# A change to a kernel

A Trainium2 kernel in Tile for eight cores. Each change is traced through the code before it is run; then its result is given, and at the end why.

## The inputs

From the reference program:

~~~python
D_MODEL = 2048
BATCH = 1
SEQ = 256
DEPTH = 1
N_META = 16
POOL_WIDTH = D_MODEL
POOL_WINDOWS = (2, 4, 8, 16)
N_POOL_GROUPS = len(POOL_WINDOWS)
POOL_GROUP = POOL_WIDTH // N_POOL_GROUPS
CONV_WIDTH = D_MODEL
CONV_K = 3
N_BRANCHES = 2
FFN_HIDDEN = ((8 * D_MODEL // 3 + 255) // 256) * 256
IN_PROJ_WIDTH = POOL_WIDTH + 3 * CONV_WIDTH + N_BRANCHES * D_MODEL
EPS = 1e-6
kernel_name = "hybrid_pool_shortconv_gated_block"
_drawn_inputs = setup_float32
def setup_float32(seed: int = 0) -> dict:
    key = jax.random.key(0)
    ks = jax.random.split(key, 16)
    f32 = jnp.float32
    nrm = lambda k, shape, scale: jax.random.normal(k, shape, f32) * scale
    return {
        "x": nrm(ks[0], (BATCH, SEQ, D_MODEL), 1.0),
        "meta_tokens": nrm(ks[1], (N_META, D_MODEL), 1.0),
        "norm_mix_g": 1.0 + nrm(ks[2], (D_MODEL,), 0.02),
        "w_in": nrm(ks[3], (D_MODEL, IN_PROJ_WIDTH), D_MODEL ** -0.5),
        "b_gate": nrm(ks[4], (N_BRANCHES * D_MODEL,), 0.02),
        "pool_w": nrm(ks[5], (N_POOL_GROUPS, POOL_GROUP, POOL_GROUP), POOL_GROUP ** -0.5),
        "pool_scale": 1.0 + nrm(ks[6], (POOL_WIDTH,), 0.02),
        "conv_w": nrm(ks[7], (CONV_K, CONV_WIDTH), CONV_K ** -0.5),
        "conv_out_w": nrm(ks[8], (CONV_WIDTH, D_MODEL), CONV_WIDTH ** -0.5),
        "w_o": nrm(ks[9], (D_MODEL, D_MODEL), D_MODEL ** -0.5),
        "norm_ffn_g": 1.0 + nrm(ks[10], (D_MODEL,), 0.02),
        "w_gate_up": nrm(ks[11], (D_MODEL, 2 * FFN_HIDDEN), D_MODEL ** -0.5),
        "w_down": nrm(ks[12], (FFN_HIDDEN, D_MODEL), FFN_HIDDEN ** -0.5),
        "norm_final_g": 1.0 + nrm(ks[13], (D_MODEL,), 0.02),
    }
def setup_float32(seed=0):
    import zlib
    import numpy as np
    out = dict(_drawn_inputs(seed))
    spreads = {}
    factors = {'norm_mix_g': 2.862,
     'b_gate': 8.0,
     'pool_scale': 26.689,
     'norm_ffn_g': 14.405,
     'norm_final_g': 7.683}
    for name, (base, spread) in spreads.items():
        noise = np.random.default_rng([zlib.crc32(name.encode()), seed]).standard_normal(out[name].shape)
        drawn = base * np.exp(spread * noise) if base else spread * noise
        out[name] = __import__('jax').numpy.asarray(drawn.astype(out[name].dtype))
    for name, factor in factors.items():
        out[name] = (out[name] * factor).astype(out[name].dtype)
    return out
def setup_inputs():
    return {k: jnp.asarray(v).astype(jnp.bfloat16) for k, v in setup_float32(0).items()}
~~~

## The kernel

This version passes the check below.

~~~python
import numpy as np
import concourse.bass as bass
from concourse import mybir
from concourse.replica_groups import get_cc_xor_peer_info
BF = mybir.dt.bfloat16
F32 = mybir.dt.float32
ALU = mybir.AluOpType
ACTF = mybir.ActivationFunctionType
ENG = mybir.EngineType
D = 2048
L = 256
NM = 16
T = L + NM
KT = D // 128
H = 5632
HC = H // 8
EPS = 1e-6
GATE_FEED, MIX_FEED, H_FEED = (0, 1), (0, 1), (1, 3)
WB = 192
GROUPS = [list(range(8))]
def input_shard_spec():
    eight = ("core_a", "core_b", "hbm")
    return {
        "pool_w": (("core_a", "core_b"), None, "hbm"),
        "pool_scale": (eight,),
        "conv_w": (None, eight),
        "conv_out_w": (None, eight),
        "w_o": (None, eight),
        "norm_ffn_g": (eight,),
        "w_down": (None, eight),
        "norm_final_g": (eight,),
    }
def window_table():
    t = np.zeros((8, 128, 4), np.float32)
    for core in range(8):
        w = 2 << (core // 2)
        t[core, :, 0] = w >= 4
        t[core, :, 1] = w >= 8
        t[core, :, 2] = w >= 16
        t[core, :, 3] = 1.0 / w
    return t.reshape(8 * 128, 4)
def kernel(tc, ins, outs):
    nc = tc.nc
    out = outs[0]
    x = ins["x"][0]
    meta = ins["meta_tokens"]
    w_in, w_gu, w_dn = ins["w_in"], ins["w_gate_up"], ins["w_down"]
    win_dram = nc.inline_tensor(window_table(), name="window_tab")
    with (
        tc.sbuf_pool(name="sb", bufs=1) as sb,
        tc.psum_pool(name="ps", bufs=8) as ps,
        tc.manual_schedule(
            engines={ENG.PE, ENG.SP, ENG.Activation, ENG.DVE, ENG.Pool}
        ),
    ):
        V, S, P = nc.vector, nc.scalar, nc.gpsimd
        TT = V.tensor_tensor
        STT = V.scalar_tensor_tensor
        def acc(shape, dtype=F32):
            return ps.tile(shape, dtype, name="acc", tag="acc")
        def sbt(shape, dtype, name, tag=None, bufs=None):
            kw = {}
            if tag:
                kw["tag"] = tag
            if bufs:
                kw["bufs"] = bufs
            return sb.tile(shape, dtype, name=name, **kw)
        def mm(o, lhsT, rhs, start, stop):
            return nc.tensor.matmul(o, lhsT=lhsT, rhs=rhs, start=start, stop=stop)
        def bcast(cc, sem, dst, src):
            inc = cc.remote_dma_broadcast_einops(
                dst, src, remote_sem=sem, repeat="R p f -> S p R f"
            )
            cc.wait_inc(sem, inc, acquire=[dst])
        def bcast_parts(cc, sem, parts, sem2=None):
            total = 0
            for i, (dst, make) in enumerate(parts):
                src = make()
                if sem2 is not None and i == 0:
                    bcast(cc, sem2, dst, src)
                    continue
                total += cc.remote_dma_broadcast_einops(
                    dst, src, remote_sem=sem, repeat="R p f -> S p R f"
                )
            cc.wait_inc(sem, total, acquire=[dst for dst, _ in parts[sem2 is not None :]])
        queue = []
        def hold(d, until):
            tc.add_manual_dep(
                d.ins, until.ins.name,
                mybir.DependencyInfo(mybir.DependencyClass.Sync, mybir.DependencyReason.DATA),
                reason="pace the DMA queue",
            )
        def feed(n, after=None):
            for _ in range(min(n, len(queue))):
                d = queue.pop(0)()
                if after is not None:
                    hold(d, after)
                    after = None
        def put(dst, src):
            queue.append(lambda: nc.sync.dma_start(out=dst, in_=src))
        xn = sbt([128, 2, D], BF, "xn", tag="xn", bufs=1)
        mn = sbt([16, D], BF, "mn")
        msq = sbt([128, KT, NM], F32, "msq")
        msum = sbt([128, NM], F32, "msum")
        ident32 = sbt([128, 128], F32, "ident32")
        ident = sbt([128, 128], BF, "ident")
        ones32 = sbt([128, 128], F32, "ones32")
        ones1 = sbt([128, 1], BF, "ones1")
        gmn = sbt([16, 128], BF, "gmn")
        vecn = sbt([14, 128], BF, "vecn")
        gmix = sbt([128, 16], F32, "gmix")
        vec = sbt([128, 14], F32, "vec")
        wintab = sbt([128, 4], F32, "wintab")
        gfin = sbt([128, 256], BF, "gfin")
        xo = sbt([128, 2, 256], BF, "xo")
        xT = sbt([128, KT, T], BF, "xT", tag="xT", bufs=1)
        z_all = sbt([128, 8, 512], BF, "z_all", tag="zp", bufs=2)
        p_peer = sbt([128, 512], BF, "p_peer")
        mix_all = sbt([128, 2, 8, 256], BF, "mix_all")
        q_all = sbt([128, 8, 2], F32, "q_all")
        xv = x.rearrange("(b p) c -> p b c", p=128)
        r128 = lambda ap: ap.rearrange("(k p) -> k p", p=128)
        P.dma_start(out=gmn[:], in_=r128(ins["norm_mix_g"]))
        def load_x(c0, c1):
            nc.sync.dma_start(out=xn[:, :, c0:c1], in_=xv[:, :, c0:c1])
        load_x(0, 256)
        load_x(256, 512)
        load_x(512, 1024)
        load_x(1024, 1536)
        pid = nc.sync.partition_id()
        warm = sbt([128, 512], BF, "warm")
        V.memset(warm[:], 0.0)
        P.memset(ones32[:], 1.0)
        P.affine_select(
            ident32[:], ones32[:], [[-1, 128]], ALU.is_equal, 0.0, base=0, channel_multiplier=1
        )
        P.dma_start(out=mn[:], in_=meta[:, :])
        V.tensor_copy(ident[:], ident32[:])
        P.memset(ones1[:], 1.0)
        P.dma_start(out=vecn[0:2, :], in_=r128(ins["norm_ffn_g"]))
        P.dma_start(out=vecn[2:4, :], in_=r128(ins["pool_scale"]))
        P.dma_start(out=vecn[4:10, :], in_=ins["conv_w"].rearrange("k (c p) -> (k c) p", p=128))
        mhalf = sbt([128, 3], F32, "mhalf")
        V.memset(mhalf[:], -0.5)
        ss = sbt([128, 3], F32, "ss")
        V.memset(ss[:], 1.0)
        dummy = sbt([128, 1], F32, "dummy")
        S.activation(dummy[:], mhalf[:, 0:1], ACTF.Sigmoid)
        wcols = w_in.rearrange("(k p) c -> p k c", p=128)
        w_sec = {}
        def load_k(src, nk, name):
            t = sbt([128, nk, 256], BF, name)
            v = src.rearrange("(k p) c -> p k c", p=128)
            for j in range(0, nk, 4):
                put(t[:, j : j + 4, :], v[:, j : j + 4, :])
            return t
        for s in (0, 3, 2, 1, 4, 5):
            if s == 5:
                wpool = sbt([128, 4, 256], BF, "wpool")
                pv = ins["pool_w"][0].rearrange("(k p) c -> p k c", p=128)
                for j in range(2):
                    k0 = (pid & 1) * 2 if j == 0 else 2 - (pid & 1) * 2
                    k0 = nc.s_assert_within(k0, 0, 2)
                    put(wpool[:, 2 * j : 2 * j + 2, :], pv[:, bass.ds(k0, 2), :])
            t = sbt([128, KT, 256], BF, f"w{s}", tag="wsec", bufs=6)
            for j in range(4):
                ks = slice(j * 4, j * 4 + 4)
                put(t[:, ks, :], wcols[:, ks, bass.ds(pid * 256 + s * D, 256)])
            w_sec[s] = t
        feed(1)
        load_x(1536, 2048)
        feed(3)
        bview = ins["b_gate"].rearrange("(k p) -> k p", p=128)
        nc.sync.dma_start(out=wintab[:], in_=win_dram[bass.ds(pid * 128, 128), :])
        nc.sync.dma_start(out=vecn[10:12, :], in_=bview[bass.ds(pid * 2, 2), :])
        nc.sync.dma_start(out=vecn[12:14, :], in_=bview[bass.ds(pid * 2 + 16, 2), :])
        feed(4)
        wconv = load_k(ins["conv_out_w"], KT, "wconv")
        wo = load_k(ins["w_o"], KT, "wo")
        gcols = w_gu.rearrange("(k p) c -> p k c", p=128)
        CH = [(0, 320), (320, 384)]
        wgu = []
        for c0, cn in CH:
            t = sbt([128, KT, 2 * cn], BF, f"wgu{c0}")
            order = [(j, a, g0) for j in range(0, 16, 4) for a, g0 in ((0, c0), (cn, H + c0))]
            if c0:
                order.sort(key=lambda e: e[1])
            for j, a, g0 in order:
                ks = slice(j, j + 4)
                put(t[:, ks, a : a + cn], gcols[:, ks, bass.ds(pid * HC + g0, cn)])
            wgu.append(t)
        put(gfin[:], ins["norm_final_g"][None, :].to_broadcast([128, 256]))
        dr = w_dn.rearrange("(r h) c -> r h c", h=HC)
        dp = w_dn.rearrange("(r h) c -> h r c", h=HC)
        wd = []
        def queue_down():
            wd.extend(sbt([128, KT, 256], BF, f"wd{j}", tag="wsec", bufs=6) for j in range(3))
            for r in range(8):
                put(
                    wd[0][16 * r : 16 * r + 16, 0:4, :],
                    dr[r, 256:320, :].rearrange("(q c) n -> c q n", c=16),
                )
            for i0, j, k0 in ((0, 0, 4), (128, 1, 0), (320, 1, 8), (448, 2, 0), (576, 2, 8)):
                for r in (0, 4):
                    put(wd[j][:, k0 + r : k0 + r + 4, :], dp[i0 : i0 + 128, r : r + 4, :])
        wps = acc([128, 512])
        for i in range(4):
            mm(wps[:], warm[:, 0:128], warm[:], True, True)
        gps = acc([128, 16], BF)
        mtp = acc([128, KT, NM], BF)
        def evac(k, tp):
            if k % 7 in (1, 3, 5):
                S.activation(xT[:, k, NM:T], tp[:], ACTF.Copy, scale=gmix[:, k : k + 1])
            else:
                V.tensor_scalar(xT[:, k, NM:T], tp[:], gmix[:, k : k + 1], None, ALU.mult)
        def transpose_meta():
            for k in range(KT):
                cs = slice(k * 128, (k + 1) * 128)
                nc.tensor.transpose(mtp[:, k, :], mn[:, cs], ident[0:16, 0:16])
        def evac_meta():
            TT(
                xT[:, :, 0:NM], mtp[:], gmix[:].unsqueeze(2).to_broadcast([128, KT, NM]), ALU.mult
            )
        u_ps = [acc([128, T]) for _ in range(2)]
        u_mm = []
        def u_part(ks):
            for k in ks:
                for c in range(2):
                    u_mm.append(
                        mm(
                            u_ps[c][:], w_sec[0][:, k, c * 128 : c * 128 + 128], xT[:, k, :],
                            k == 0, k == KT - 1,
                        )
                    )
        tps = []
        for k in range(KT):
            tp = acc([128, L], BF)
            cs = slice(k * 128, (k + 1) * 128)
            nc.tensor.transpose(tp[:, 0:128], xn[:, 0, cs], ident[:])
            nc.tensor.transpose(tp[:, 128:L], xn[:, 1, cs], ident[:])
            tps.append(tp)
            if k == 1:
                nc.tensor.transpose(gps[:], gmn[:], ident[0:16, 0:16])
                V.tensor_copy(gmix[:], gps[:])
            if k == 7:
                transpose_meta()
            if k >= 1:
                for n, t in enumerate(tps):
                    evac(k - len(tps) + 1 + n, t)
                tps = []
            if k == 8:
                evac_meta()
            if k == 11:
                u_part(range(0, 4))
        junk = wgu[0][:, 0:4, :].rearrange("p a b -> p (a b)")
        S.activation(msq[:], mtp[:], ACTF.Square)
        S.activation(junk[:, 0:2048], xn[:, 0, :], ACTF.Square, accum_out=ss[:, 0:1])
        junk2 = wgu[1][:, 0:3, :].rearrange("p a b -> p (a b)")[:, 0:2048]
        STT(
            junk2, xn[:, 1, :], 1.0, xn[:, 1, :], ALU.mult, ALU.mult, accum_out=ss[:, 1:2]
        )
        V.tensor_reduce(
            msum[:], msq[:].rearrange("p k t -> p t k"), mybir.AxisListType.X, ALU.add
        )
        pid_p = P.partition_id()
        P.tensor_copy(xo[:], xn[:, :, bass.ds(nc.s_assert_within(pid_p, 0, 7) * 256, 256)])
        def rsqrt_mean(o, ssq, n, name):
            t = sbt([128, n], F32, name)
            V.tensor_scalar(t[:], ssq, 1.0 / D, EPS, ALU.mult, ALU.add)
            P.tensor_tensor(o, t[:], mhalf[:, 0:n], ALU.pow)
        def proj(s, c0, interleave=False):
            w = w_sec[s]
            o = [acc([128, T - c0]) for _ in range(2)]
            order = (
                [(c, k) for k in range(KT) for c in range(2)]
                if interleave
                else [(c, k) for c in range(2) for k in range(KT)]
            )
            ms = [
                mm(o[c][:], w[:, k, c * 128 : c * 128 + 128], xT[:, k, c0:T], k == 0, k == KT - 1)
                for c, k in order
            ]
            return o, ms
        feed(4)
        u_part(range(4, KT))
        feed(4, u_mm[0])
        feed(4, u_mm[-1])
        mps = acc([16, 1])
        mm(mps[:], msum[:], ones32[:, 0:1], True, True)
        V.tensor_copy(ss[0:16, 2:3], mps[:])
        rr = sbt([128, 3], F32, "rr")
        rsqrt_mean(rr[:], ss[:], 3, "ms")
        diag = sbt([128, 3, 128], F32, "diag", tag="diag", bufs=1)
        for b in range(3):
            V.tensor_scalar(diag[:, b, :], ident32[:], rr[:, b : b + 1], None, ALU.mult)
        rbc = sbt([128, T], F32, "rbc")
        rbc2 = sbt([128, T], F32, "rbc2")
        vps = acc([128, 14], BF)
        v_ps = [acc([128, T - 14]) for _ in range(2)]
        v_mm = []
        def v_part(ks):
            for k in ks:
                for c in range(2):
                    v_mm.append(
                        mm(
                            v_ps[c][:], w_sec[3][:, k, c * 128 : c * 128 + 128], xT[:, k, 14:T],
                            k == 0, k == KT - 1,
                        )
                    )
        v_part(range(0, 8))
        nc.tensor.transpose(vps[:], vecn[:], ident[0:14, 0:14])
        rp = acc([128, T])
        mm(rp[:, 0:NM], ones32[:], diag[:, 2, 0:NM], True, True)
        mm(rp[:, NM : NM + 128], ones32[:], diag[:, 0, :], True, True)
        mm(rp[:, NM + 128 : T], ones32[:], diag[:, 1, :], True, True)
        v_part(range(8, 16))
        V.tensor_copy(rbc[:], rp[:])
        V.tensor_copy(vec[:], vps[:])
        TT(rbc2[:], rbc[:], rbc[:], ALU.mult)
        gffn = lambda c: vec[:, c : 1 + c]
        pscale = lambda c: vec[:, 2 + c : 3 + c]
        convw = lambda k, c: vec[:, 4 + 2 * k + c : 5 + 2 * k + c]
        bga = lambda c: vec[:, 10 + c : 11 + c]
        bgb = lambda c: vec[:, 12 + c : 13 + c]
        pooled = sbt([128, 512], BF, "pooled")
        def tmp(n, name):
            return sbt([128, n], F32, name, tag="tmp", bufs=10)
        us = []
        for c in range(2):
            u = tmp(T, f"u{c}")
            TT(u[:], u_ps[c][:], rbc[:], ALU.mult)
            us.append(u)
        av = {(n, c): tmp(T, f"a{n}{c}") for n in (2, 4, 8, 16) for c in range(2)}
        for c in range(2):
            TT(av[2, c][:, 1:T], us[c][:, 1:T], us[c][:, 0 : T - 1], ALU.add)
        for i, n in enumerate((4, 8, 16)):
            d = n // 2
            for c in range(2):
                STT(
                    av[n, c][:, n - 1 : T], av[d, c][:, d - 1 : T - d], wintab[:, i : i + 1],
                    av[d, c][:, n - 1 : T], ALU.mult, ALU.add,
                )
        for c in range(2):
            STT(
                pooled[:, c * 256 : c * 256 + 256], av[16, c][:, NM:T], wintab[:, 3:4],
                us[c][:, NM:T], ALU.mult, ALU.subtract,
            )
        gc_ps, gc_mm = proj(2, 14)
        feed(4, v_mm[-1])
        vr = []
        for c in range(2):
            t = sbt([128, 258], F32, f"vr{c}")
            TT(t[:], v_ps[c][:], rbc2[:, 14:T], ALU.mult)
            vr.append(t)
        h_all = sbt([128, 2, 8, 256], BF, "h_all", tag="xn", bufs=1)
        with tc.collective(
            replica_groups=GROUPS,
            shared_outs=[z_all[:], p_peer[:], mix_all[:], h_all[:], q_all[:]], sems=9,
        ) as cc:
            for arm in tc.SwitchCoreId([ENG.Pool]):
                peer = get_cc_xor_peer_info(arm.logical, 1, node_id_4=arm.node_id_4)
                cc.remote_dma(
                    p_peer[:], pooled[:], remote_sem=cc.sems[0], pid=peer.peer_pid,
                    routing_id=peer.peer_routing_id, dma_engine_mask=peer.peer_dma_mask,
                )
                cc.wait_inc(cc.sems[0], peer.peer_dma_mask.bit_count(), acquire=[p_peer[:]])
            cr = []
            cv = [tmp(258, f"cv{c}") for c in range(2)]
            t0 = [tmp(256, f"cs{c}") for c in range(2)]
            t1 = [tmp(256, f"ct{c}") for c in range(2)]
            t2 = [tmp(256, f"cu{c}") for c in range(2)]
            cr = [sbt([128, 256], F32, f"cw{c}") for c in range(2)]
            for c in range(2):
                TT(cv[c][:], gc_ps[c][:], vr[c][:], ALU.mult)
                V.tensor_scalar(t0[c][:], cv[c][:, 0:256], convw(0, c), None, ALU.mult)
            for c in range(2):
                STT(t1[c][:], cv[c][:, 1:257], convw(1, c), t0[c][:], ALU.mult, ALU.add)
            for c in range(2):
                STT(t2[c][:], cv[c][:, 2:258], convw(2, c), t1[c][:], ALU.mult, ALU.add)
            for c in range(2):
                TT(cr[c][:], t2[c][:], rbc[:, NM:T], ALU.mult)
            gb_ps, gb_mm = proj(1, NM)
            feed(2, gc_mm[-1])
            z = sbt([128, 512], BF, "z")
            zc = lambda c: slice(c * 256, c * 256 + 256)
            def make_z(c):
                z_ops.append(TT(z[:, zc(c)], gb_ps[c][:], cr[c][:], ALU.mult))
                return z[:, zc(c)]
            z_ops = []
            bcast_parts(
                cc, cc.sems[1], [(z_all[:, :, zc(c)], lambda c=c: make_z(c)) for c in range(2)]
            )
            zi = z_ops[-1]
            ta = []
            ga_ps, ga_mm = proj(4, NM)
            feed(4, zi)
            ya = [acc([128, 256]) for _ in range(2)]
            for c in range(2):
                for k in range(4):
                    ymm = mm(
                        ya[c][:], wpool[:, k, c * 128 : c * 128 + 128],
                        (pooled, p_peer)[k // 2][:, (k % 2) * 256 : (k % 2) * 256 + 256], k == 0, k == 3,
                    )
            feed(6, ymm)
            for c in range(2):
                t = tmp(256, f"gal{c}")
                TT(t[:], ga_ps[c][:], rbc[:, NM:T], ALU.mult)
                g = sbt([128, 256], F32, f"ga{c}")
                S.activation(g[:], t[:], ACTF.Sigmoid, bias=bga(c))
                t = sbt([128, 256], F32, f"ta{c}")
                STT(t[:], ya[c][:], pscale(c), g[:], ALU.mult, ALU.mult)
                ta.append(t)
            def gate_b(h):
                hs = slice(NM + h * 128, NM + h * 128 + 128)
                out_ = []
                for c in range(2):
                    o = acc([128, 128])
                    for k in range(KT):
                        gmm = mm(
                            o[:], w_sec[5][:, k, c * 128 : c * 128 + 128], xT[:, k, hs],
                            k == 0, k == KT - 1,
                        )
                    t = tmp(128, f"gbl{h}{c}")
                    TT(t[:], o[:], rbc[:, hs], ALU.mult)
                    g = sbt([128, 128], F32, f"gb{h}{c}")
                    S.activation(g[:], t[:], ACTF.Sigmoid, bias=bgb(c))
                    out_.append(g)
                feed(GATE_FEED[h], gmm)
                return out_
            queue_down()
            mixs = sbt([128, 2, 256], BF, "mixs")
            hsend = sbt([128, 2, 256], BF, "hsend")
            hb = sbt([128, 2, 256], BF, "hb")
            qs = sbt([128, 2], F32, "qs")
            sq = []
            def branches(h, gb):
                hs = slice(h * 128, h * 128 + 128)
                yb = [acc([128, 128]) for _ in range(2)]
                order = [(c, k) for c in range(2) for k in range(KT)]
                if h == 0:
                    order = [(c, k) for k in range(12) for c in range(2)]
                    order += [(c, k) for c in range(2) for k in range(12, KT)]
                for c, k in order:
                    a = (k % 2) * 256 + h * 128
                    mm(
                        yb[c][:], wconv[:, k, c * 128 : c * 128 + 128],
                        z_all[:, k // 2, a : a + 128], k == 0, k == KT - 1,
                    )
                last = []
                def make(c):
                    t = sbt([128, 128], F32, f"tb{h}{c}", tag="tb", bufs=2)
                    TT(t[:], yb[c][:], gb[c][:], ALU.mult)
                    m = mixs[:, h, c * 128 : c * 128 + 128]
                    last.append(TT(m, t[:], ta[c][:, hs], ALU.add))
                    return m
                bcast_parts(
                    cc, cc.sems[2 + h],
                    [
                        (mix_all[:, h, :, c * 128 : c * 128 + 128], lambda c=c: make(c))
                        for c in range(2)
                    ],
                    cc.sems[7] if h else None,
                )
                last = last[-1]
                feed(MIX_FEED[h], last)
            def out_proj(h):
                last = []
                o_ps = [acc([128, 128]) for _ in range(2)]
                for c in range(2):
                    mm(o_ps[c][:], xo[:, h, c * 128 : c * 128 + 128], ident[:], True, False)
                order = [(c, k) for c in range(2) for k in range(KT)]
                if h:
                    order = [(c, k) for k in range(0, KT, 2) for c in range(2)]
                    order += [(c, k) for c in range(2) for k in range(1, KT, 2)]
                for n, (c, k) in enumerate(order):
                    mm(
                        o_ps[c][:], wo[:, k, c * 128 : c * 128 + 128],
                        mix_all[:, h, k // 2, (k % 2) * 128 : (k % 2) * 128 + 128],
                        False, (c, k) == [e for e in order if e[0] == c][-1],
                    )
                def make(c):
                    o = o_ps[c]
                    hc = hsend[:, h, c * 128 : c * 128 + 128]
                    last.append(V.tensor_scalar(hc, o[:], gffn(c), None, ALU.mult))
                    t = sbt([128, 128], BF, f"sq{h}{c}")
                    S.activation(t[:], o[:], ACTF.Square)
                    S.copy(hb[:, c, h * 128 : h * 128 + 128], o[:])
                    sq.append(t)
                    return hc
                bcast_parts(
                    cc, cc.sems[4 + h],
                    [
                        (h_all[:, h, :, c * 128 : c * 128 + 128], lambda c=c: make(c))
                        for c in range(2)
                    ],
                    None if h else cc.sems[8],
                )
                last = last[-1]
                feed(H_FEED[h], last)
            gb0 = gate_b(0)
            branches(0, gb0)
            gb1 = gate_b(1)
            S.activation(dummy[:], mhalf[:, 0:1], ACTF.Silu)
            branches(1, gb1)
            out_proj(0)
            out_proj(1)
            wa, wb = wgu
            ta_cols = (0, 256, 384, 128, 512)
            og0, om, ou1, og1, ou2 = oa = [acc([128, 256]) for _ in range(5)]
            def up_gate(ks, h):
                for k in ks:
                    for o, a in zip(oa, ta_cols):
                        last = mm(
                            o[:, h * 128 : h * 128 + 128], wa[:, k, a : a + 128],
                            h_all[:, h, k // 2, (k % 2) * 128 : (k % 2) * 128 + 128],
                            k == 0 and h == 0, False,
                        )
                    if k % 4 == 3:
                        feed(2, last)
            up_gate((0, 2, 1, 3), 0)
            qp = acc([128, 2])
            for h in range(2):
                for c in range(2):
                    mm(qp[:, h : h + 1], sq[2 * h + c][:], ones1[:], c == 0, c == 1)
            V.tensor_copy(qs[:], qp[:])
            bcast(cc, cc.sems[6], q_all[:], qs[:])
            up_gate(range(4, 8), 0)
            up_gate(range(0, 8), 1)
        act_all = [
            sbt([128, 8, 256], BF, "act_p4", tag="wsec", bufs=6),
            sbt([128, 8, 512], BF, "act_p23", tag="zp", bufs=2),
            sbt([128, 8, 512], BF, "act_p01", tag="zp", bufs=2),
        ]
        fin = sbt([128, 2, 8, 256], BF, "fin", tag="wsec", bufs=6)
        fq_all = sbt([128, 8, 2, 2], F32, "fq_all")
        act_m = sbt([128, 4, 256], BF, "act_m")
        with tc.collective(
            replica_groups=GROUPS,
            shared_outs=[act_m[:], *[a[:] for a in act_all], fin[:], fq_all[:]], sems=8,
        ) as cc:
            qt = sbt([128, 2], F32, "qt")
            V.tensor_reduce(
                qt[:], q_all[:].rearrange("p r h -> p h r"), mybir.AxisListType.X, ALU.add
            )
            fr = sbt([128, 2], F32, "fr")
            rsqrt_mean(fr[:], qt[:], 2, "fms")
            fdiag = sbt([128, 2, 128], F32, "fdiag", tag="diag", bufs=1)
            for h in range(2):
                V.tensor_scalar(fdiag[:, h, :], ident32[:], fr[:, h : h + 1], None, ALU.mult)
            fbc = sbt([128, 256], F32, "fbc")
            def ffn_mm(o, lhs, h):
                for k in range(KT):
                    rhs = h_all[:, h, k // 2, (k % 2) * 128 : (k % 2) * 128 + 128]
                    last = mm(o[:, h * 128 : h * 128 + 128], lhs(k), rhs, k == 0, k == KT - 1)
                return last
            def ffn_mm_all(o, lhs):
                for k in range(KT):
                    rhs = h_all[:, :, k // 2, (k % 2) * 128 : (k % 2) * 128 + 128]
                    last = mm(
                        o[:].rearrange("p (h t) -> p h t", h=2), lhs(k), rhs, k == 0, k == KT - 1
                    )
                return last
            cols = lambda w, a: (lambda k: w[:, k, a : a + 128])
            def up_gate_rest(n0, n1):
                for n in range(n0, n1):
                    o, a = oa[n], ta_cols[n]
                    for k in range(8, KT):
                        last = mm(
                            o[:].rearrange("p (h t) -> p h t", h=2), wa[:, k, a : a + 128],
                            h_all[:, :, k // 2, (k % 2) * 128 : (k % 2) * 128 + 128],
                            False, k == KT - 1,
                        )
                    feed(1, last)
            up_gate_rest(0, 2)
            fp = acc([128, 256])
            for h in range(2):
                mm(fp[:, h * 128 : h * 128 + 128], ones32[:], fdiag[:, h, :], True, True)
            V.tensor_copy(fbc[:], fp[:])
            up_gate_rest(2, 5)
            def gated(gate, ups, dst, n=128):
                gr = sbt([n, 256], F32, "gr", tag="gr", bufs=2)
                TT(gr[:], gate, fbc[0:n, :], ALU.mult)
                sg = sbt([n, 256], F32, "sg", tag="sg", bufs=2)
                S.activation(sg[:], gr[:], ACTF.Silu)
                sf = sbt([n, 256], F32, "sf", tag="sf", bufs=2)
                TT(sf[:], sg[:], fbc[0:n, :], ALU.mult)
                for r0, (t, p0, pn) in ups:
                    last = TT(dst[r0 : r0 + pn, :], t[p0 : p0 + pn, :], sf[r0 : r0 + pn, :], ALU.mult)
                return last
            acts = [sbt([128, 256], BF, f"act{i}") for i in range(2)]
            am = sbt([64, 256], BF, "am")
            send = cc.remote_dma_broadcast_einops
            pat = "R p f -> S p R f"
            gated(og0[:], [(0, (om, 64, 64)), (64, (ou1, 0, 64))], acts[0][:])
            inc = send(act_all[0][:], acts[0][:], remote_sem=cc.sems[0], repeat=pat)
            gated(og1[:], [(0, (ou1, 64, 64)), (64, (ou2, 0, 64))], acts[1][:])
            inc += send(act_all[1][:, :, 0:256], acts[1][:], remote_sem=cc.sems[0], repeat=pat)
            gated(om[0:64, :], [(0, (ou2, 64, 64))], am[:], 64)
            inc += send(
                act_m[:], am[:], remote_sem=cc.sems[0], repeat="R (q c) t -> S (R c) q t", sizes={"q": 4}
            )
            cc.wait_inc(
                cc.sems[0], inc, acquire=[act_all[0][:], act_all[1][:, :, 0:256], act_m[:]]
            )
            og, ou = {}, {}
            for kind, i in (("g", 0), ("g", 1), ("u", 0), ("g", 2), ("u", 1), ("u", 2)):
                o = acc([128, 256])
                (og if kind == "g" else ou)[i] = o
                last = ffn_mm_all(o, cols(wb, i * 128 + (0 if kind == "g" else 384)))
                feed(3, last)
                if kind == "g":
                    continue
                ab = sbt([128, 256], BF, f"actb{i}")
                last = gated(og[i][:], [(0, (o, 0, 128))], ab[:])
                dst = (act_all[1][:, :, 256:512], act_all[2][:, :, 0:256], act_all[2][:, :, 256:512])[i]
                bcast(cc, cc.sems[1 + i], dst, ab[:])
            feed(100, last)
            klist = [(act_m[:, q, :], wd[0][:, q, :]) for q in range(4)]
            klist += [(act_all[0][:, r, :], wd[0][:, 4 + r, :]) for r in range(8)]
            for j in (1, 2):
                for i in range(2):
                    klist += [
                        (act_all[j][:, r, i * 256 : i * 256 + 256], wd[j][:, 8 * i + r, :])
                        for r in range(8)
                    ]
            S.activation(dummy[:], mhalf[:, 0:1], ACTF.Square)
            S.activation(dummy[:], dummy[:], ACTF.Sqrt)
            eps = sbt([128, 1], F32, "eps")
            V.memset(eps[:], EPS)
            nk = len(klist)
            down_mm = []
            def down(o, b, cols_, ns):
                for n in ns:
                    a, w = klist[n]
                    down_mm.append(
                        mm(o, a[:, b * 128 : b * 128 + 128], w[:, cols_], False, n == nk - 1)
                    )
            def residual(o, b, c, cols_, start):
                mm(o, hb[:, c, b * 128 : b * 128 + 128], ident[:, cols_], start, False)
            cut = [[slice(0, 128), slice(128, 256)], [slice(0, WB), slice(WB, 256)]]
            o_d = [[acc([128, s.stop - s.start]) for s in cs] for cs in cut]
            def fill(b, runs, ns):
                for n in ns:
                    for c in runs:
                        down(o_d[b][c][:], b, cut[b][c], (n,))
            for b in range(2):
                first = set()
                for c in range(2):
                    h0 = c * 128
                    for i, s in enumerate(cut[b]):
                        lo, hi = max(s.start, h0), min(s.stop, h0 + 128)
                        if lo < hi:
                            residual(
                                o_d[b][i][:, lo - s.start : hi - s.start], b, c,
                                slice(lo - h0, hi - h0), i not in first,
                            )
                            first.add(i)
            both, late = nk - 8, nk - 8
            for n in range(late):
                fill(0, (0, 1), (n,))
                if n < both:
                    fill(1, (0,), (n,))
            for c in range(2):
                fill(0, (c,), range(late, nk))
            fill(1, (0,), range(both, nk))
            fs = [
                [sbt([128, s.stop - s.start], BF, f"fs{b}{c}") for c, s in enumerate(cut[b])]
                for b in range(2)
            ]
            jk = sbt([128, 256], BF, "jk")
            fq = sbt([128, 2, 2], F32, "fq")
            V.memset(fq[:], 0.0)
            oc_all = sbt([128, 2, D], BF, "oc", tag="xT", bufs=1)
            fo = [sbt([128, 1], F32, f"fo{b}") for b in range(2)]
            def square(o, sl, b, c):
                S.activation(jk[:, sl], o, ACTF.Square, accum_out=fq[:, b, c : c + 1])
            def inv_rms(b):
                ft = sbt([128, 1], F32, f"ft{b}")
                if b:
                    V.tensor_reduce(ft[:], fq_all[:, :, b, :], mybir.AxisListType.XY, ALU.add)
                else:
                    fj = sbt([128, 8, 2], F32, "fj")
                    S.activation(fj[:], fq_all[:, :, b, :], ACTF.Copy, accum_out=ft[:])
                fm = sbt([128, 1], F32, f"fm{b}")
                S.activation(fm[:], ft[:], ACTF.Sqrt, bias=eps[:], scale=1.0 / D)
                V.reciprocal(fo[b][:], fm[:])
            def scale(b, r0, r1):
                ov = oc_all[:, b].rearrange("p (r c) -> p r c", c=256)
                V.tensor_scalar(ov[:, r0:r1, :], fin[:, b, r0:r1, :], fo[b][:, 0:1], None, ALU.mult)
            def scale_act(b, r0, r1):
                ov = oc_all[:, b].rearrange("p (r c) -> p r c", c=256)
                S.activation(ov[:, r0:r1, :], fin[:, b, r0:r1, :], ACTF.Copy, scale=fo[b][:, 0:1])
            def store(b, q, c0, c1):
                return q.dma_start(out=out[0, b * 128 : b * 128 + 128, c0:c1], in_=oc_all[:, b, c0:c1])
            def weigh(b, c):
                return TT(fs[b][c][:], o_d[b][c][:], gfin[:, cut[b][c]], ALU.mult)
            def share(b, c):
                return send(
                    fin[:, b, :, cut[b][c]], fs[b][c][:], remote_sem=cc.sems[(5, 7)[b]], repeat=pat
                )
            weigh(0, 0)
            inc = share(0, 0)
            square(o_d[0][0][:], cut[0][0], 0, 0)
            weigh(0, 1)
            square(o_d[0][1][:], cut[0][1], 0, 1)
            bcast(cc, cc.sems[4], fq_all[:, :, 0], fq[:, 0])
            inc += share(0, 1)
            cc.wait_inc(cc.sems[5], inc, acquire=[fin[:, 0]])
            weigh(1, 0)
            inc = share(1, 0)
            inv_rms(0)
            square(o_d[1][0][:], cut[1][0], 1, 0)
            scale(0, 0, 4)
            fill(1, (1,), range(nk))
            square(o_d[1][1][:], cut[1][1], 1, 1)
            bcast(cc, cc.sems[6], fq_all[:, :, 1], fq[:, 1])
            held = weigh(1, 1)
            inc += share(1, 1)
            cc.wait_inc(cc.sems[7], inc, acquire=[fin[:, 1]])
            scale(0, 4, 6)
            scale_act(0, 6, 8)
            hold(store(0, nc.sync, 0, 1024), held)
            store(0, nc.sync, 1024, D)
            inv_rms(1)
            scale(1, 0, 2)
            scale(1, 2, 6)
            scale_act(1, 6, 8)
            store(1, nc.sync, 0, 512)
            store(1, nc.sync, 512, 1536)
            store(1, S, 1536, D)
~~~

## The check

Each version is built for the chip and then run in the instruction-level simulator with its race detector on. The run must end, and the outputs must be finite and agree with the reference within bounds. A version can fail by a data race, a semaphore race, a deadlock, NaN or inf, wrong values, a read of memory that it has not written, or a refusal by the build. The simulator fills memory that was never written with NaN and refuses most reads of bytes that still belong to an earlier tile. Tile gives a tile its slot at its first write; tiles of one tag take their slots in the order in which the code first writes them, while other ready work may be reordered; a deadlock over slots is found when the kernel is built.

## Change 1, to the kernel above

~~~diff
--- before.py
+++ after.py
@@ -105,7 +105,8 @@
         ident32 = sbt([128, 128], F32, "ident32")
         ident = sbt([128, 128], BF, "ident")
         ones32 = sbt([128, 128], F32, "ones32")
-        ones1 = sbt([128, 1], BF, "ones1")
+        ones = sbt([128, 128], BF, "ones")
+        gsel = sbt([16, 256], BF, "gsel")
         gmn = sbt([16, 128], BF, "gmn")
         vecn = sbt([14, 128], BF, "vecn")
         gmix = sbt([128, 16], F32, "gmix")
@@ -130,20 +131,21 @@
         pid = nc.sync.partition_id()
         warm = sbt([128, 512], BF, "warm")
         V.memset(warm[:], 0.0)
+        V.memset(gsel[:], 0.0)
         P.memset(ones32[:], 1.0)
         P.affine_select(
             ident32[:], ones32[:], [[-1, 128]], ALU.is_equal, 0.0, base=0, channel_multiplier=1
         )
         P.dma_start(out=mn[:], in_=meta[:, :])
+        P.dma_start(out=gsel[0:1, :], in_=ins["norm_final_g"][None, :])
         V.tensor_copy(ident[:], ident32[:])
-        P.memset(ones1[:], 1.0)
         P.dma_start(out=vecn[0:2, :], in_=r128(ins["norm_ffn_g"]))
         P.dma_start(out=vecn[2:4, :], in_=r128(ins["pool_scale"]))
         P.dma_start(out=vecn[4:10, :], in_=ins["conv_w"].rearrange("k (c p) -> (k c) p", p=128))
-        mhalf = sbt([128, 3], F32, "mhalf")
+        V.memset(ones[:], 1.0)
+        mhalf = sbt([128, NM], F32, "mhalf")
         V.memset(mhalf[:], -0.5)
-        ss = sbt([128, 3], F32, "ss")
-        V.memset(ss[:], 1.0)
+        ss = sbt([128, 2], F32, "ss")
         dummy = sbt([128, 1], F32, "dummy")
         S.activation(dummy[:], mhalf[:, 0:1], ACTF.Sigmoid)
         wcols = w_in.rearrange("(k p) c -> p k c", p=128)
@@ -189,7 +191,6 @@
                 ks = slice(j, j + 4)
                 put(t[:, ks, a : a + cn], gcols[:, ks, bass.ds(pid * HC + g0, cn)])
             wgu.append(t)
-        put(gfin[:], ins["norm_final_g"][None, :].to_broadcast([128, 256]))
         dr = w_dn.rearrange("(r h) c -> r h c", h=HC)
         dp = w_dn.rearrange("(r h) c -> h r c", h=HC)
         wd = []
@@ -244,6 +245,9 @@
                 V.tensor_copy(gmix[:], gps[:])
             if k == 7:
                 transpose_meta()
+                gfps = acc([128, 256])
+                mm(gfps[:], ones[0:16, :], gsel[:], True, True)
+                S.copy(gfin[:], gfps[:])
             if k >= 1:
                 for n, t in enumerate(tps):
                     evac(k - len(tps) + 1 + n, t)
@@ -259,15 +263,21 @@
         STT(
             junk2, xn[:, 1, :], 1.0, xn[:, 1, :], ALU.mult, ALU.mult, accum_out=ss[:, 1:2]
         )
-        V.tensor_reduce(
-            msum[:], msq[:].rearrange("p k t -> p t k"), mybir.AxisListType.X, ALU.add
-        )
         pid_p = P.partition_id()
         P.tensor_copy(xo[:], xn[:, :, bass.ds(nc.s_assert_within(pid_p, 0, 7) * 256, 256)])
         def rsqrt_mean(o, ssq, n, name):
             t = sbt([128, n], F32, name)
             V.tensor_scalar(t[:], ssq, 1.0 / D, EPS, ALU.mult, ALU.add)
             P.tensor_tensor(o, t[:], mhalf[:, 0:n], ALU.pow)
+        def split_diag(r, n, name):
+            hi, lo = (sbt([128, n, 128], BF, f"{name}{i}") for i in range(2))
+            for b in range(n):
+                V.tensor_scalar(hi[:, b, :], ident[:], r[:, b : b + 1], None, ALU.mult)
+                STT(lo[:, b, :], ident[:], r[:, b : b + 1], hi[:, b, :], ALU.mult, ALU.subtract)
+            return hi, lo
+        def sum_rows(o, parts):
+            for i, p in enumerate(parts):
+                mm(o, ones[:], p, i == 0, i == len(parts) - 1)
         def proj(s, c0, interleave=False):
             w = w_sec[s]
             o = [acc([128, T - c0]) for _ in range(2)]
@@ -285,14 +295,16 @@
         u_part(range(4, KT))
         feed(4, u_mm[0])
         feed(4, u_mm[-1])
-        mps = acc([16, 1])
-        mm(mps[:], msum[:], ones32[:, 0:1], True, True)
-        V.tensor_copy(ss[0:16, 2:3], mps[:])
-        rr = sbt([128, 3], F32, "rr")
-        rsqrt_mean(rr[:], ss[:], 3, "ms")
-        diag = sbt([128, 3, 128], F32, "diag", tag="diag", bufs=1)
-        for b in range(3):
-            V.tensor_scalar(diag[:, b, :], ident32[:], rr[:, b : b + 1], None, ALU.mult)
+        rr = sbt([128, 2], F32, "rr")
+        rsqrt_mean(rr[:], ss[:], 2, "ms")
+        xdiag = split_diag(rr, 2, "xdiag")
+        V.tensor_reduce(
+            msum[:], msq[:].rearrange("p k t -> p t k"), mybir.AxisListType.X, ALU.add
+        )
+        mhi = sbt([128, NM], BF, "mhi")
+        mlo = sbt([128, NM], BF, "mlo")
+        V.tensor_copy(mhi[:], msum[:])
+        TT(mlo[:], msum[:], mhi[:], ALU.subtract)
         rbc = sbt([128, T], F32, "rbc")
         rbc2 = sbt([128, T], F32, "rbc2")
         vps = acc([128, 14], BF)
@@ -310,11 +322,11 @@
         v_part(range(0, 8))
         nc.tensor.transpose(vps[:], vecn[:], ident[0:14, 0:14])
         rp = acc([128, T])
-        mm(rp[:, 0:NM], ones32[:], diag[:, 2, 0:NM], True, True)
-        mm(rp[:, NM : NM + 128], ones32[:], diag[:, 0, :], True, True)
-        mm(rp[:, NM + 128 : T], ones32[:], diag[:, 1, :], True, True)
+        sum_rows(rp[:, 0:NM], [p[:] for p in (mhi, mlo)])
+        sum_rows(rp[:, NM:T], [p[:].rearrange("p b t -> p (b t)") for p in xdiag])
         v_part(range(8, 16))
-        V.tensor_copy(rbc[:], rp[:])
+        rsqrt_mean(rbc[:, 0:NM], rp[:, 0:NM], NM, "mms")
+        V.tensor_copy(rbc[:, NM:T], rp[:, NM:T])
         V.tensor_copy(vec[:], vps[:])
         TT(rbc2[:], rbc[:], rbc[:], ALU.mult)
         gffn = lambda c: vec[:, c : 1 + c]
@@ -521,7 +533,7 @@
             qp = acc([128, 2])
             for h in range(2):
                 for c in range(2):
-                    mm(qp[:, h : h + 1], sq[2 * h + c][:], ones1[:], c == 0, c == 1)
+                    mm(qp[:, h : h + 1], sq[2 * h + c][:], ones[:, 0:1], c == 0, c == 1)
             V.tensor_copy(qs[:], qp[:])
             bcast(cc, cc.sems[6], q_all[:], qs[:])
             up_gate(range(4, 8), 0)
@@ -544,9 +556,7 @@
             )
             fr = sbt([128, 2], F32, "fr")
             rsqrt_mean(fr[:], qt[:], 2, "fms")
-            fdiag = sbt([128, 2, 128], F32, "fdiag", tag="diag", bufs=1)
-            for h in range(2):
-                V.tensor_scalar(fdiag[:, h, :], ident32[:], fr[:, h : h + 1], None, ALU.mult)
+            fdiag = split_diag(fr, 2, "fdiag")
             fbc = sbt([128, 256], F32, "fbc")
             def ffn_mm(o, lhs, h):
                 for k in range(KT):
@@ -573,8 +583,7 @@
                     feed(1, last)
             up_gate_rest(0, 2)
             fp = acc([128, 256])
-            for h in range(2):
-                mm(fp[:, h * 128 : h * 128 + 128], ones32[:], fdiag[:, h, :], True, True)
+            sum_rows(fp[:], [p[:].rearrange("p b t -> p (b t)") for p in fdiag])
             V.tensor_copy(fbc[:], fp[:])
             up_gate_rest(2, 5)
             def gated(gate, ups, dst, n=128):
~~~

### Trace

1. The diff, hunk by hunk.
   - `ones1` becomes `ones` [128,128] BF; `gsel` [16,256] BF is new.
   - DVE zeroes `gsel`, a Pool DMA fills row 0, DVE fills `ones`. `mhalf` grows to 16 columns; `ss` shrinks to 2 and loses its memset.
   - The `put` of `gfin` leaves the paced queue.
   - At `k == 7` a new "acc" tile `gfps` gets one matmul, and ACT copies it to `gfin`.
   - The `msum` reduction moves later; `split_diag` and `sum_rows` are new.
   - `mps` and `diag` go; `rr` has 2 columns; `xdiag0/1`, `mhi`, `mlo` are new.
   - `rp` is formed by bf16 matmuls; the meta columns of `rbc` come through `rsqrt_mean`.
   - `qp` uses `ones[:, 0:1]`; `fdiag` and `fp` use the split form.

2. Is `gsel` complete before its matmul? `V.memset(gsel[:], 0.0)` writes all 16 rows, then `P.dma_start(out=gsel[0:1, :], ...)` overwrites row 0 with 256 values; `norm_final_g` is sharded over eight, 2048/8 = 256. Tile tracks the overlap, so the DMA follows the memset and the matmul follows the DMA. `ones[0:16, :]` as stationary and `gsel` as moving give [128,256], each row the gain plus 15 zeros. The products are exact in fp32 and the bf16 copy is exact too, so `gfin` holds what the broadcast DMA gave. `weigh` is the reader, far later.

3. Can `gfps` jam the eight banks? First writes run wps, tp0, tp1, gps, tp2 to tp7, mtp, gfps, tp8 to tp11, u0, u1, tp12 onward. `mtp` stays live until `S.activation(msq[:], mtp[:], ...)`, which ACT reaches after its evacuation of tp15. A strict rotation would make tp13 wait for `mtp` even in the earlier version (wps 0, mtp 10, tp13 18), which built; slots therefore come from whichever is free. At k = 7 the live ones are tp7, mtp and gfps, with at most a few unevacuated predecessors. `S.copy(gfin[:], gfps[:])` stands on ACT ahead of the later evacuations and needs only the matmul, `gsel` and `ones`, none of which waits on anything later on ACT. From k = 11, mtp, u0 and u1 hold three, leaving five for tp tiles. No cycle.

4. Queue counts without the `gfin` entry. Puts before `queue_down`: 26 + 8 + 16 = 50. Feeds before it: 1+3+4, then 4+4+4, then 4+2+4+6 = 36, leaving 14: six of `wgu0` and eight of `wgu320`. GATE/MIX/H feeds give 0+0+1+1+1+3 = 6, which finishes `wgu0` before `up_gate` just as before. The four feeds of 2 in `up_gate` finish `wgu320`. Then `up_gate_rest` feeds five, now all `wd0` pieces (formerly `gfin` and four). Thirteen remain for six feeds of 3. The `wd` tiles take "wsec" slots of earlier `w` tiles, whose matmuls precede; the tag order is unchanged. Nothing stalls on the shift.

5. SBUF space, padded to 32 B, in bytes per partition of the earlier version.
   - xn 8192, mn 4096, msq 1024, msum 64, ident32 512, ident 256, ones32 512, ones1 32, gmn 256, vecn 256, gmix 64, vec 64, wintab 32, gfin 512, xo 1024: 16896.
   - xT 8704, zp 16384, p_peer 1024, mix_all 8192, q_all 64, warm 1024, mhalf/ss/dummy 96: 52384.
   - wpool 2048, wsec 49152, wconv and wo 16384, wgu 45056: 165024.
   - ms/rr 64, diag 1536, rbc pair 2176, pooled 1024, tmp 10880, vr 2112, cw 2048, z 1024, ga/ta 4096, gb 2048: 192032.
   - mixs/hsend/hb 3072, qs 32, tb 1024, sq 1024, fq_all 128, act_m 2048, qt/fr/fms 96, fbc 1024, gr/sg/sf 6144: 206624.
   - act 1024, am 512, actb 1536, eps 32, fs 1024, jk 512, fq 32, fo/ft/fm 192, fj 64: 211552.
   The change adds 224 (`ones`), 512 (`gsel`), 32 (`mhalf`), −1536 + 2048 (the split diagonals), 64 (`mhi`, `mlo`), 64 (`mms`): 1408, total 212960. The Trainium skill's SBUF page leaves about 208 KiB, 212992 B. It fits, with 32 B spare.

6. Does `ss` need its lost memset? Column 2 existed only for meta and is gone. Columns 0 and 1 are written on all 128 partitions by `accum_out`. If that added to old contents, it would read uninitialised bytes. The Trainium skill's VectorE page describes an accumulator output as a second instruction with no inputs whose output is the destination, so it overwrites. On ACT, the existing `ft` with no prior write shows the same.

7. The split diagonal. `hi` is `ident * r` rounded to bf16; `STT(lo[:, b, :], ident[:], r, hi, ALU.mult, ALU.subtract)` gives r − hi on the diagonal and 0 − 0 elsewhere. All inputs start at partition 0, all in SBUF, the pointer scalar is fp32; nothing here is a PSUM operand. `ones.T @ hi + ones.T @ lo` returns r[t] in every row, with about 16 mantissa bits. The rearranged moving operand is [128,256], matching `rp[:, NM:T]`, 272 − 16 = 256, and `fp`.

8. Accumulation in `rp`: `mhi` with start, `mlo` without, both on columns 0..15; then the `xdiag` pair on 16..271 of the same bank. Does the second start damage the first group? The Trainium skill's PSUM page says it clears bits over the bank, not data, and the first group is already finished. 272 fp32 is 1088 B, within one bank. `v_part` writes other banks.

9. Meta normalisation. `msum` sums squares over k per partition; the ones matmul finishes the sum over 128 partitions and broadcasts it. `rsqrt_mean(rbc[:, 0:NM], rp[:, 0:NM], NM, "mms")`: DVE reads PSUM into the SBUF tile `mms`, and Pool reads only `mms` and `mhalf[:, 0:16]`, so Pool never touches PSUM. Pool writes columns 0..15 and DVE 16..271, disjoint; `TT(rbc2...)` on DVE waits for Pool. Pool's prior work needs nothing later on DVE. No loop of waits.

10. Old names: `ones1`, `diag` and `mps` have no remaining reader; `ones32` still feeds `affine_select`. `qp` reads `ones[:, 0:1]`, bf16 [128,1], written by the memset.

11. Weighing: the tightest places are the 32 B of SBUF slack and the meta columns of `rbc`. The riskiest new access is the Pool write of `rbc[:, 0:NM]`, closed by the SBUF temporary in `rsqrt_mean` and tracked reads. No fault is found; the forecast is a pass, with space as the residual risk.

Verdict before the run: it passes the check (chance of passing: 86 in 100).

### Result

The version was refused by the build.

~~~text
ValueError: Not enough space for pool "sb" with 207.96875 kb per partition, max_allocated=0 in MemoryType.SB. There was 207.8740234375 kb per partition left
Pool allocated at kernel.py:50
~~~

## Trying a fix

The message says pool "sb" needs 207.96875 kb per partition, which is 212960 B, while 207.8740234375 kb, 212863 B, was left: 97 B too many. Step 5 of the trace counts the same 212960 B but holds it against 212992 B, 129 B more than the build has. The change adds 1408 B to 211552 B, and its largest new single-use tile beside the split diagonals is `gsel = sbt([16, 256], BF, "gsel")`, 512 B on every partition. A repair has to free at least 97 B without dropping a value. `gsel` is last read by the `gfps` matmul at `k == 7`, and `jk`, also 256 bf16 columns, is first written in the last phase by `square` and never read. One slot can serve both. This touches no operand of the new arithmetic.

~~~diff
--- before.py
+++ after.py
@@ -107,5 +107,5 @@
         ones32 = sbt([128, 128], F32, "ones32")
         ones = sbt([128, 128], BF, "ones")
-        gsel = sbt([16, 256], BF, "gsel")
+        gsel = sbt([16, 256], BF, "gsel", tag="gsel", bufs=1)
         gmn = sbt([16, 128], BF, "gmn")
         vecn = sbt([14, 128], BF, "vecn")
@@ -677,5 +677,5 @@
                 for b in range(2)
             ]
-            jk = sbt([128, 256], BF, "jk")
+            jk = sbt([128, 256], BF, "jk", tag="gsel", bufs=1)
             fq = sbt([128, 2, 2], F32, "fq")
             V.memset(fq[:], 0.0)
~~~

The shared slot removes 512 B, so the pool asks for 212448 B against 212863 B, with 415 B spare. `jk` waits only for the `gfps` matmul, which needs nothing from the last phase, so no loop of waits arises. Tiles of 128 and 64 partitions already share the tag "gr". The remaining risk is a fault in the new bf16 sums or in bank use that the refusal hid, since nothing was simulated yet. Chance of passing: 86 in 100.

The patched version passed the check.

The run confirms that the build accepts the pool with `jk` in the slot of `gsel`, and that the new bf16 sums and the bank use pass the check; the patched version was not run on a chip. The patch cures the fault for the check. It gives up no part of the change, and the one wait it adds is on a matmul long finished. It does touch an operand of the new arithmetic: `gsel` is the moving operand of the `gfps` matmul, and the patch changes its slot but not its values. `ones32` and `ident32`, both dead after the setup, could share slots likewise.

## Why change 1 failed

The deciding rule is that the pool's padded total per partition must not exceed the bytes that the builder has left. The exact limit comes from the build's message; the Trainium skill's SBUF page gives about 208 KiB. Before the change these lines were protected by a margin of 1311 B, and the change adds 97 B more than that.

On a chip. The build refuses this version, so no program exists and nothing reaches a chip.

The trace in hindsight. Step 5 failed at its last line: "It fits, with 32 B spare." Its sum was right to the byte. The assumption was that a limit stated as approximate is exactly 208 × 1024 B.

The printed code proved only that 211552 B fits. The change went 1408 B past that, and a margin of 32 B under a rounded figure could not carry a pass. Step 11 named space as the residual risk, yet it still forecast a pass at 86 in 100. The feed counts of step 4 hold on recount. The patched version passed with the new arithmetic untouched, so no second fault showed.

To carry over. When a change adds tiles to an SBUF pool already near full, compare the padded byte total with the total known to build as well as with the rounded 208 KiB. A spare of a few tens of bytes under a limit stated as approximate does not show that the pool fits.
